# A change to a kernel

A Trainium2 kernel in raw Bass. Each change is traced through the code before it is run; then its result is given, and at the end why.

## The inputs

From the reference program:

~~~python
D_MODEL = 1024
BATCH = 1
SEQ = 256
DEPTH = 1
ATTN_HEADS = 6
ATTN_HEAD_DIM = 64
ATTN_WIDTH = ATTN_HEADS * ATTN_HEAD_DIM
MOBA_BLOCK = 256
MOBA_TOPK = 3
MOBA_QUERY_CHUNK = 64
SSD_HEADS = 6
SSD_HEAD_DIM = 64
SSD_WIDTH = SSD_HEADS * SSD_HEAD_DIM
SSD_GROUPS = 2
SSD_STATE = 128
SSD_CONV = 4
SSD_CHUNK = 128
XBC_WIDTH = SSD_WIDTH + 2 * SSD_GROUPS * SSD_STATE
POOL_WINDOWS = (2, 4, 8, 16)
POOL_GROUPS = len(POOL_WINDOWS)
POOL_GROUP_DIM = 64
POOL_WIDTH = POOL_GROUPS * POOL_GROUP_DIM
MIX_WIDTH = ATTN_WIDTH + SSD_WIDTH + POOL_WIDTH
IN_PROJ_WIDTH = 3 * ATTN_WIDTH + SSD_WIDTH + XBC_WIDTH + SSD_HEADS + POOL_WIDTH
FFN_HIDDEN = ((8 * D_MODEL // 3 + 255) // 256) * 256
NORM_EPS = 1e-6
NEG_INF = -1e30
CTX_LEN = 256
GRID_W = 64
N_HEADS = 8
HEAD_DIM = 64
D_ATTN = N_HEADS * 2 * HEAD_DIM
D_HYENA = D_MODEL
SHORT_CONV = 3
FILTER_EMB = 33
FILTER_ORDER = 64
DECAY_TARGET = 1e-2
FAST_DECAY_PCT = 0.3
SLOW_DECAY_PCT = 1.5
D_FF = 2816
ROPE_THETA = 10000.0
def setup_inputs(seed=0):
    out = dict(first_inputs(seed))
    for name, value in second_inputs(seed + 1).items():
        if name != "x":
            out[name + "_2"] = value
    return out
def setup_inputs(seed=0):
    import zlib
    import numpy as np
    out = dict(_drawn_inputs(seed))
    spreads = {}
    factors = {'conv_b': 3.688,
     'b_ada_2': 3.528,
     'norm_g_2': 4.758,
     'hy_conv_b_2': 8.0,
     'filt_b1_2': 6.502,
     'filt_b2_2': 5.885,
     'filt_b3_2': 4.794,
     'filt_freq_2': 8.0,
     'lambda_k1_2': 8.0,
     'subln_g_2': 8.0}
    for name, (base, spread) in spreads.items():
        noise = np.random.default_rng([zlib.crc32(name.encode()), seed]).standard_normal(out[name].shape)
        drawn = base * np.exp(spread * noise) if base else spread * noise
        out[name] = jnp.asarray(drawn.astype(out[name].dtype))
    for name, factor in factors.items():
        out[name] = (out[name] * factor).astype(out[name].dtype)
    return out
~~~

## The kernel

This version passes the check below. Parts that the changes do not touch are left out, as marked.

~~~python
from contextlib import ExitStack
import numpy as np
import concourse.bass as bass
from concourse import mybir
F32 = mybir.dt.float32
F32R = mybir.dt.float32r
ALU = mybir.AluOpType
ACT = mybir.ActivationFunctionType
AX = mybir.AxisListType
P = 128
D = 1024
KD = D // P
T = 256
# ... lines 14 to 21 left out
HEADS1 = 6
# ... lines 23 to 33 left out
COL, NPAR = {}, 0
# ... lines 35 to 43 left out
def constants():
# ... lines 45 to 60 left out
    axis, half, i = p // 32 % 2, p // 16 % 2, p % 16
# ... lines 62 to 69 left out
    dft[:, 0:2] = np.cos(th).reshape(2, P, T).transpose(1, 0, 2)
    dft[:, 2:4] = np.sin(th).reshape(2, P, T).transpose(1, 0, 2)
    dft[:, 4:6] = (np.cos(th).T / 256).reshape(2, P, T).transpose(1, 0, 2)
    dft[:, 6:8] = (np.sin(th).T / 256).reshape(2, P, T).transpose(1, 0, 2)
# ... lines 74 to 77 left out
    z = np.concatenate([tl, np.cos(f * w), -np.sin(f * w)], axis=-1).astype(np.float32)
    zt = np.zeros((64, T), np.float32)
    zt[:33] = z.T
    deltas = np.linspace(np.log(1e-2) / 1.5, np.log(1e-2) / 0.3, D, dtype=np.float32)
# ... lines 82 to 87 stand in the diff
        self.weights = "in2" if name in IN2 else name.replace("_head", "")
        self.cols, self.body = cols, body
        self.first = IN2.get(name, 0) if first is None else first
        self.trips = slabs // body
        assert self.trips * body == slabs
def plan():
    st = [Stage("in1_head", HEAD_SLABS, body=HEAD_SLABS),
          Stage("in1", N_IN1 - HEAD_SLABS, first=HEAD_SLABS),
          Stage("out1", KD), Stage("up1", 2 * KH), Stage("down1", 2 * KD, kt=KHH, per_out=2),
          Stage("up2", 2 * KH, cols=2 * T), Stage("down2", 2 * KD, kt=KHH, per_out=2, cols=2 * T),
# ... lines 98 to 113 left out
def build(nc, d, out):
    stages, order = plan()
    with ExitStack() as ctx:
        def keep(name, shape, dt=F32):
            return ctx.enter_context(nc.sbuf_tensor(name, shape, dt))
        def place(at, name, shape, dt=F32):
            with ExitStack() as held:
                if at:
                    held.enter_context(nc.sbuf_tensor(f"below_{name}", [P, at // 4], F32))
                return held.enter_context(nc.sbuf_tensor(name, shape, dt))
        names = {}
        def sem(name):
            if name not in names:
                names[name] = ctx.enter_context(nc.semaphore(name))
            return names[name]
        KB = 1024
# ... lines 130 to 151 stand in the diff
        cT = place(22 * KB, "cT", [P, 7, T])
        mixT = place(29 * KB, "mixT", [P, KD, T])
# ... lines 154 to 167 left out
        pools = place(78 * KB, "pools", [P, 6, T])
        yssd = place(84 * KB, "yssd", [P, 3, T])
# ... lines 170 to 176 stand in the diff
        pr1 = place(46 * KB, "pr1", [P, 2, T])
        hh2 = place(0, "hh2", [P, KH, 2 * T], F32R)
# ... lines 179 to 198 left out
        hsd = place(82 * KB, "hsd", [P, 2, 2 * D])
        filt = place(98 * KB, "filt", [64, 5, T])
        zT = place(104 * KB, "zT", [64, T])
        utok = place(66 * KB, "utok", [P, 2, D])
        yre = place(74 * KB, "yre", [P, 2, D])
        yim = place(82 * KB, "yim", [P, 2, D])
# ... lines 205 to 208 left out
        ps = ctx.enter_context(nc.psum_tensor("ps", [P, 8, 512], F32))
        def cc(name, n=1):
            return con[:, CC[name]:CC[name] + n]
# ... lines 212 to 218 stand in the diff
        block = ctx.enter_context(nc.Block())
        def slab(st, i, c):
            return st.s0 + st.body * i + c
        def uses(st, i, oc):
            b = oc % BANKS
            per_trip = len([k for k in range(st.body // st.per_out) if k % BANKS == b])
            return st.uses0[b] + per_trip * i + oc // BANKS
        def ahead(st, i, c):
            if c + HL < st.body:
                return st, i, c + HL
            if isinstance(i, int) and i == st.trips - 1:
                return (st.next, 0, c + HL - st.body) if st.next else None
            return st, i + 1, c + HL - st.body
# ... lines 232 to 238 left out
        def wait(eng, s, n):
            if not (isinstance(n, int) and n <= 0):
                eng.wait_ge(s, n)
        def drained(eng, st):
            for b in range(BANKS):
                wait(eng, bank_free[b], st.uses1[b])
        SPLIT = [m for m in NORMS if m[:3] in ("mix", "ffn", "pre", "mod")]
        UPDATE = [m for m in NORMS if m not in SPLIT]
        def norm_of(m):
            x, c = slice(0, T), slice(T, 2 * T)
            src, cols = xT, (c if m[-2:] == "2c" else x)
            if m[:4] == "post":
                src, cols = proj, (c if m == "post_mix2" else cols)
            gain = {"mix1": lambda k: pc("norm_mix", k), "ffn1": lambda k: pc("norm_ffn", k),
                    "final1": lambda k: pc("norm_final", k)}.get(m)
            if gain is None:
                row = ["pre2x", "pre2c", "post2x", "post2c", "mod2x", "mod2c", "post_mix2", "pre3",
                       "post3"].index(m)
                gain = lambda k: gmod[:, row, k:k + 1]
            q = {"pre2": 0, "mod2": 3, "pre3": 6}.get(m[:4])
# ... lines 259 to 265 stand in the diff
            sp.dma_start(xT[:, :, 0:T], d["x"]).then_inc(sem("x_landed"), 16)
            sp.dma_start(con[:, :], d["consts"]).then_inc(sem("con_landed"), 16)
            sp.dma_start(par[:, :], d["params"]).then_inc(sem("par_landed"), 16)
            def load(st, i, c):
                r = (st.s0 + c) % RAW
                wait(sp, lo_done, slab(st, i, c) - RAW + 1)
# ... lines 272 to 295 stand in the diff
                    sp.dma_start(rope[:, :, :], d["rope"]).then_inc(sem("rope_landed"), 16)
# ... lines 297 to 308 stand in the diff
        @block.gpsimd
        def _(pool):
# ... lines 311 to 314 left out
            def step(ins):
                nonlocal n
                n += 1
                ins.then_inc(sem("pool_step"), 1)
                pool.wait_ge(sem("pool_step"), n)
            sums = [u1[:, POOL1:POOL1 + 2, :], pools[:, 0:2, :], pools[:, 2:4, :],
                    pools[:, 4:5, :], pools[:, 5:6, :]]
            for lvl in range(4):
# ... lines 323 to 325 left out
                step(pool.tensor_tensor(to[:, :, w:T], a[:, :, w:T], a[:, :, 0:T - w], ALU.add))
                step(pool.tensor_copy(to[:, :, 0:w], a[:, :, 0:w]))
            for g, s in enumerate((pools[0:64, 0, :], pools[64:128, 2, :], pools[0:64, 4, :],
                                   pools[64:128, 5, :])):
                h0, tl = 64 * (g % 2), g // 2
                step(pool.tensor_tensor(s, s, rcount[h0:h0 + 64, tl, :], ALU.mult))
                pool.tensor_tensor(pools[h0:h0 + 64, tl, :], s, u1[h0:h0 + 64, POOL1 + tl, :],
# ... lines 333 to 339 stand in the diff
            def split(st, i, c):
                s, r, h, n = slab(st, i, c), (st.s0 + c) % RAW, (st.s0 + c) % HL, st.kt * P
                lap = (st.s0 + c) // RAW + (i if st.body == RAW else 0)
                act.wait_ge(raw_landed[r], 16 * lap + 16)
                wait(act, slab_used, s - HL + 1)
                act.activation(hi[:, h, 0:n], raw[:, r, 0:n], ACT.Copy).then_inc(hi_done, 1)
            def epilogue(st, i, c):
                oc, col, kind = c // st.per_out, st.body * i + c, st.name
# ... lines 348 to 352 left out
                if kind == "in1_head" or kind == "in1":
                    act.wait_ge(slab_used, n_used)
                    to = u1[:, 16 + c, :] if kind == "in1_head" else u1[:, col, :]
                    act.activation(to, got, ACT.Copy).then_inc(bank_free[b], 1)
                elif kind[:2] == "up":
                    q = c // 2
                    sg, pr, hh = (sg2, pr2, hh2) if st.cols > T else (sg1, pr1, hh1)
                    if c % 2 == 0:
                        act.wait_ge(slab_used, n_used)
                        act.activation(sg[:, q, :], got, ACT.Silu).then_inc(bank_free[b], 1)
# ... lines 363 to 366 left out
                elif kind in ("down2", "down3", "o2"):
# ... lines 368 to 370 left out
                    act.activation(proj[:, j, o:o + st.cols], got, ACT.Copy).then_inc(bank_free[b], 1)
                elif kind[:3] == "hy_" and kind != "hy_out":
# ... lines 373 to 375 left out
                    act.activation(to, got, ACT.Identity,
                                   scale=par[:, bass.ds(COL["hy_w"] + 24 + j, 1)],
# ... lines 378 to 392 left out
            def stage(name):
                st = stages[name]
                def body(i):
# ... lines 396 to 400 left out
                if name[:2] == "up":
                    act.activation(idle[:, 0:1], cc("zero"), ACT.Silu).then_inc(sem("primed"), 1)
                trips(act, st, body)
            def norm(m):
                n = NORMS.index(m)
                src, cols, _, shift = norm_of(m)
                act.activation(sq[:, :, :], src[:, :, cols], ACT.Square).then_inc(sem("sq_ready"), 1)
                act.wait_ge(sem("stat_ready"), n + 1)
                wait(act, sem("rinv_ready"), n)
                act.activation(rtmp[:, :], ps[:, STAT, 0:T], ACT.Sqrt, scale=1.0 / D,
                               bias=cc("eps")).then_inc(sem("root_ready"), 1)
                if m in SPLIT:
                    s = SPLIT.index(m)
                    for k in range(KD):
                        act.wait_ge(sem("xg_ready"), 8 * s + k + 1)
                        act.activation(nh[:, k, cols], xg[:, k, :], ACT.Identity, bias=shift(k))\
                           .then_inc(sem("nh_ready"), 1)
# ... lines 418 to 424 stand in the diff
            act.wait_ge(sem("con_landed"), 16)
            act.wait_ge(sem("par_landed"), 16)
            norm("mix1")
            stage("in1_head")
            stage("in1")
            act.activation(small[0:6, 0:1], pc("a_log")[0:6, :], ACT.Exp).then_inc(sem("a_ready"), 1)
# ... lines 431 to 433 left out
            act.activation(dtA[0:6, 3, :], dtA[0:6, 3, :], ACT.Exp, scale=-1.0).then_inc(sem("dt_step"), 1)
# ... lines 435 to 438 left out
            act.activation(vtok[:, :, :], ps[:, 5:7, 0:384], ACT.Copy).then_inc(sem("vtok_copied"), 1)
# ... lines 440 to 443 left out
            for h in range(HEADS1):
# ... lines 445 to 448 left out
                for qt, (a, b) in enumerate(((0, 128), (128, 384))):
                    act.activation(prob[:, r, a:b], scor[:, r, a:b], ACT.Exp,
                                   bias=small[:, 2 + 2 * h + qt:3 + 2 * h + qt],
                                   accum_out=small[:, 14 + 2 * h + qt:15 + 2 * h + qt])\
                       .then_inc(sem("prob_ready"), 1)
                act.wait_ge(sem("pt_ready"), h + 1)
                act.activation(pT[:, r, :], ps[:, 2 + r, 0:384], ACT.Copy).then_inc(sem("pt_copied"), 1)
# ... lines 456 to 459 left out
            act.activation(cT[:, :, :], cT[:, :, :], ACT.Silu).then_inc(sem("cT_ready"), 1)
            act.activation(u1[:, Z1:Z1 + 3, :], u1[:, Z1:Z1 + 3, :], ACT.Silu).then_inc(sem("z_ready"), 1)
            act.wait_ge(sem("bt_ready"), 1)
            act.activation(btok[:, :, :], ps[:, STAT, 64:320].rearrange("p (g n) -> p g n", g=2),
                           ACT.Copy).then_inc(sem("btok_copied"), 1)
# ... lines 465 to 474 left out
            act.activation(prev[:, :], ps[:, 5, 0:384], ACT.Copy).then_inc(sem("prev_copied"), 1)
            for t in range(2):
                act.wait_ge(sem("pool_ready"), 1)
                act.activation(mixT[:, 6 + t, :], ps[:, 6, t * T:t * T + T], ACT.Copy,
                               scale=pc("pool_scale", t)).then_inc(sem("pool_copied"), 1)
# ... lines 480 to 482 left out
            act.activation(yroot[:, :, :], ps[:, 3:5, 0:T], ACT.Sqrt, scale=1.0 / 192, bias=cc("eps"))\
# ... lines 484 to 487 left out
            act.activation(nh[:, :, 0:T], mixT[:, :, :], ACT.Copy).then_inc(sem("mix_hi"), 1)
            stage("out1")
            drained(act, stages["out1"])
            norm("ffn1")
            stage("up1")
            stage("down1")
# ... lines 494 to 499 stand in the diff
            act.wait_ge(sem("ctx_landed"), 16)
            norm("pre2c")
            stage("up2")
            stage("down2")
            drained(act, stages["down2"])
# ... lines 505 to 515 left out
            def move_head(r):
                act.wait_ge(sem("pt2_ready"), r + 1)
                act.activation(pT2[:, r % 2, :, :], ps[:, 4 + r % 2, :].rearrange("p (k q) -> p k q", k=4),
                               ACT.Copy).then_inc(sem("pt2_copied"), 1)
            def take_out(r):
                act.wait_ge(sem("o2_ready"), r + 1)
                act.activation(otok[:, r, :], ps[:, 6 + r % 2, 0:P], ACT.Copy).then_inc(sem("otok_ready"), 1)
            for r in range(2 * HEADS2):
# ... lines 524 to 526 left out
                for m in range(2):
                    act.activation(p2[:, r % 2, m, :], ps[:, 2 * (r % 2) + m, :], ACT.Exp,
                                   scale=0.125, bias=small[:, 96 + 2 * r + m:97 + 2 * r + m],
                                   accum_out=small[:, 128 + 2 * r + m:129 + 2 * r + m])\
# ... lines 531 to 543 left out
            for g in range(4):
                tt, half = g // 2, g % 2
# ... lines 546 to 550 left out
            for g in range(8):
                to = kre if g < 4 else kim
                ft, half = g % 4 // 2, g % 2
# ... lines 554 to 564 left out
            act.activation(nh[:, :, T:2 * T], yhy[:, :, :], ACT.Copy).then_inc(sem("yhy_hi"), 1)
# ... lines 566 to 568 left out
            act.activation(nh[:, :, 0:T], tT[:, :, :], ACT.Copy).then_inc(sem("t_hi"), 1)
# ... lines 570 to 579 left out
        def _(dve):
            n = 0
            def step(ins):
                nonlocal n
                n += 1
                ins.then_inc(sem("dve_step"), 1)
                return n
            def after(k):
                dve.wait_ge(sem("dve_step"), k)
# ... lines 589 to 593 left out
            def short_taps(c, col, st, b, to):
# ... lines 595 to 600 left out
                dve.scalar_tensor_tensor(to[:, 1:T], ps[:, b, 0:T - 1], w0, to[:, 1:T], ALU.mult,
                                         ALU.add).then_inc(sem("conv_left"), 1)
                dve.wait_ge(sem("conv_left"), done)
                return done, w2
            def epilogue(st, i, c):
                oc, col, kind = c // st.per_out, st.body * i + c, st.name
# ... lines 607 to 616 left out
                elif kind[:3] == "hy_" and kind != "hy_out":
                    to = cvt[:, c, :] if kind == "hy_v" else (u if kind == "hy_x1" else x0)[:, col, :]
                    done, w2 = short_taps(c, (i,), st, b, to)
                    dve.scalar_tensor_tensor(to[:, 0:T - 1], ps[:, b, 1:T], w2, to[:, 0:T - 1],
                                             ALU.mult, ALU.add).then_inc(bank_free[b], 1)
# ... lines 622 to 625 left out
                elif kind in ("k2", "q2"):
# ... lines 627 to 641 left out
                    dve.tensor_tensor(to[:, col, 0:T], same, part, ALU.add).then_inc(sem("rot_done"), 1)
# ... lines 643 to 652 left out
            def stage(name):
                st = stages[name]
                sg, pr, hh, hl = (sg2, pr2, hh2, hl2) if st.cols > T else (sg1, pr1, hh1, hl1)
                def body(i):
                    for c in range(st.body):
# ... lines 658 to 666 left out
                        if name[:2] == "up" and c % 2:
                            dve.wait_ge(sem("hh_done"), pairs_before(name) + 2 * i + q + 1)
                            dve.tensor_tensor(hl[:, 2 * i + q, :], pr[:, q, :],
# ... lines 670 to 676 stand in the diff
                dve.wait_ge(sem("root_ready"), k0 + 1)
                dve.reciprocal(rinv[:, :], rtmp[:, :]).then_inc(sem("rinv_ready"), 1)
# ... lines 679 to 684 left out
                if m in UPDATE:
# ... lines 686 to 690 left out
                    for k in range(KD):
                        after(ks[k])
                        dve.tensor_tensor(xT[:, k, to], xT[:, k, to], xg[:, k, :], ALU.add)\
# ... lines 694 to 699 left out
                for k in range(KD):
                    dve.wait_ge(sem("nh_ready"), 8 * s + k + 1)
                    dve.scalar_tensor_tensor(nl[:, k, cols], xg[:, k, :], shift(k),
                                             nh[:, k, cols].bitcast(F32), ALU.add, ALU.subtract)\
                       .then_inc(sem("nl_ready"), 1)
            dve.memset(small[:, :], 0.0).then_inc(sem("dve_step"), 1)
# ... lines 706 to 711 stand in the diff
            norm("mix1")
            stage("in1_head")
            stage("in1")
            drained(dve, stages["in1"])
            dve.tensor_scalar(dtA[0:6, 2, :], u1[0:6, DT1, :], pc("dt_bias")[0:6, :], None, ALU.add)\
               .then_inc(sem("dt_biased"), 1)
            dve.wait_ge(sem("dt_step"), 3)
            k1 = step(dve.scalar_tensor_tensor(dtA[0:6, 0, :], dtA[0:6, 2, :], 0.0, dtA[0:6, 3, :],
                                               ALU.max, ALU.add))
            after(k1)
# ... lines 722 to 733 left out
            def conv_tile(j):
# ... lines 735 to 737 left out
                for lag in (1, 2, 3):
                    after(k)
                    ins = dve.scalar_tensor_tensor(cT[:, j, lag:T], src[:, 0:T - lag],
                                                   pc("conv_w", 7 * (3 - lag) + j), cT[:, j, lag:T],
                                                   ALU.mult, ALU.add)
                    if lag < 3:
                        k = step(ins)
                ins.then_inc(sem("conv1_done"), 1)
            for h in range(HEADS1):
# ... lines 747 to 750 left out
                dve.scalar_tensor_tensor(scor[:, r, :], ps[:, r, 0:384], 0.125, cc("mask384", 384),
                                         ALU.mult, ALU.add).then_inc(sem("scores_masked"), 1)
                dve.wait_ge(sem("scores_masked"), h + 1)
                for qt, (a, b) in enumerate(((0, 128), (128, 384))):
                    o = 2 + 2 * h + qt
# ... lines 756 to 761 stand in the diff
                after(k)
                for qt, (a, b) in enumerate(((0, 128), (128, 384))):
                    dve.tensor_scalar(prob[:, r, a:b], prob[:, r, a:b],
# ... lines 765 to 770 stand in the diff
            dve.wait_ge(sem("xs_ready"), 1)
            for ch in range(2):
                dve.tensor_tensor(xdt[:, ch, :].rearrange("p (h d) -> p h d", h=6),
                                  ps[:, 5 + ch, 0:384].rearrange("p (h d) -> p h d", h=6),
                                  dtok(ch, 0).unsqueeze(2).broadcast_to([P, 6, 64]), ALU.mult)\
                   .then_inc(sem("xdt_ready"), 1)
            dve.wait_ge(sem("acum_ready"), 1)
            k = step(dve.tensor_copy(small[:, 40:64], ps[:, STAT, 32:56]))
            after(k)
# ... lines 780 to 782 left out
            for j in range(12):
# ... lines 784 to 786 left out
                dve.scalar_tensor_tensor(seg[:, j, :], ps[:, j // 4, (j % 4) * P:(j % 4) * P + P],
                                         small[:, 40 + 6 * ch + h:41 + 6 * ch + h], cc("maskT", P),
                                         ALU.subtract, ALU.add).then_inc(sem("seg_ready"), 1)
# ... lines 790 to 817 left out
            for t, a, b, g in ((0, 0, 128, 0), (1, 0, 64, 0), (1, 64, 128, 1), (2, 0, 128, 1)):
                ins = dve.scalar_tensor_tensor(mixT[a:b, 3 + t, :], yssd[a:b, t, :],
                                               pc("ssd_norm", t)[a:b, :], yrg[a:b, g, :],
                                               ALU.mult, ALU.mult)
                if t < 2:
                    step(ins)
            ins.then_inc(sem("mix_ready"), 1)
            dve.wait_ge(sem("mix_hi"), 1)
            dve.tensor_tensor(nl[:, :, 0:T], mixT[:, :, :], nh[:, :, 0:T].bitcast(F32), ALU.subtract)\
               .then_inc(sem("mix_lo"), 1)
# ... lines 828 to 846 stand in the diff
            after(k)
            stage("down1")
            dve.wait_ge(sem("lam_exp"), 1)
            k = step(dve.tensor_tensor(small[:, 85:86], small[:, 83:84], small[:, 82:83], ALU.subtract))
            after(k)
            k = step(dve.tensor_scalar(small[:, 86:87], small[:, 85:86], LAM_INIT, None, ALU.subtract))
# ... lines 853 to 860 stand in the diff
                norm(m)
            for name in ("hy_x1", "hy_v", "hy_x0"):
                stage(name)
# ... lines 864 to 869 stand in the diff
                if r:
                    dve.wait_ge(sem("pmix_ready"), r)
                o = 128 + 2 * r
                k = step(dve.reciprocal(small[:, 224:226], small[:, o:o + 2]))
                after(k)
                k = step(dve.tensor_tensor(small[:, 226:227], small[:, 225:226], nlam, ALU.mult))
                after(k)
                k = step(dve.tensor_scalar(b, b, small[:, 226:227], None, ALU.mult))
                after(k)
                dve.scalar_tensor_tensor(a, a, small[:, 224:225], b, ALU.mult, ALU.add)\
                   .then_inc(sem("pmix_ready"), 1)
            def square_sum(r):
# ... lines 882 to 884 left out
                dve.tensor_tensor_reduce(out=rtmp[:, 0:P], in0=otok[:, r, :], in1=otok[:, r, :], scale=1.0,
                                         scalar=0.0, op0=ALU.mult, op1=ALU.add,
                                         accum_out=small[:, 192 + r:193 + r]).then_inc(sem("oss_ready"), 1)
# ... lines 888 to 926 left out
            for g in range(8):
                lt, q = g // 4, g % 4
                dve.wait_ge(sem("h_ready"), g + 1)
                ins = dve.tensor_tensor(hfb[:, lt, q * 512:q * 512 + 512], ps[:, g % 4, :],
# ... lines 931 to 948 left out
            for g in range(4):
                ft, half = g // 2, g % 2
# ... lines 951 to 962 left out
                dve.tensor_tensor(yim[:, ft, w], t0, t1, ALU.add).then_inc(sem("yf_ready"), 1)
# ... lines 964 to 998 left out
        def _(pe):
            mm = nc.tensor.matmul
            def dense_token_major(st, i, c):
                h = (st.s0 + c) % HL
                pe.wait_ge(lo_done, slab(st, i, c) + 1)
                for tt in range(4):
                    if c == 0:
                        wait(pe, bank_free[tt], uses(st, i, tt))
# ... lines 1007 to 1014 left out
            def dense(st, i, c, x_hi, x_lo, ready=None):
# ... lines 1016 to 1019 left out
                if part == 0:
                    wait(pe, bank_free[b], uses(st, i, oc))
                for k in range(st.kt):
                    wk = slice(k * P, k * P + P)
                    kk = part * st.kt + k
                    first = part == 0 and k == 0
                    last = part == st.per_out - 1 and k == st.kt - 1
# ... lines 1027 to 1033 left out
            def stage(name, x_hi=nh, x_lo=nl, ready=None):
                st = stages[name]
                def body(i, ready=None):
                    for c in range(st.body):
# ... lines 1038 to 1041 left out
                first = 0
                if ready or st.trips == 1:
                    body(0, ready)
                    first = 1
# ... lines 1046 to 1057 stand in the diff
                wait(pe, sem("root_ready"), n)
                for k in range(KD):
                    o = mm(ps[:, STAT, 0:T], ones, sq[:, k, :], start=(k == 0), stop=(k == KD - 1))
# ... lines 1061 to 1078 stand in the diff
            drained(pe, stages["in1"])
            for tt in range(2):
# ... lines 1081 to 1084 left out
            def scores(h):
# ... lines 1086 to 1089 left out
                mm(ps[:, h % 2, 0:P], q[:, 0:P], k[:, 0:P], start=True, stop=True)
# ... lines 1091 to 1100 left out
            def values(h):
# ... lines 1102 to 1107 left out
                mm(ps[a:a + 64, 5 + t % 2, 0:T], vtok[:, 0, 64 * h:64 * h + 64], pT[:, h % 2, 0:T],
                   start=True, stop=False)
                mm(ps[a:a + 64, 5 + t % 2, P:T], vtok[:, 1, 64 * h:64 * h + 64], pT[:, h % 2, T:3 * P],
# ... lines 1111 to 1113 left out
            for ch in range(2):
                for kind in range(2):
                    o = pe.transpose(ps[:, STAT, 12 * ch + 6 * kind:12 * ch + 6 * kind + 6],
                                     dtA[0:6, kind, ch * P:ch * P + P], ident[0:6, 0:6])
            o.then_inc(sem("dtok_ready"), 1)
# ... lines 1119 to 1130 stand in the diff
                   start=True, stop=True)
            for ch in range(2):
                o = mm(ps[:, STAT, 44 + 6 * ch:50 + 6 * ch], ones, small[:, 166 + 12 * ch:172 + 12 * ch],
                       start=True, stop=True)
            o.then_inc(sem("acum_ready"), 1)
            pe.wait_ge(sem("pt_copied"), HEADS1)
            pe.wait_ge(sem("scores_masked"), HEADS1)
            for b in range(3):
# ... lines 1139 to 1145 stand in the diff
                for j in range(NT1):
                    o = pe.transpose(ps[:, 5 + tt, j * P:j * P + P], cT[:, j, tt * P:tt * P + P], ident)
            o.then_inc(sem("xs_ready"), 1)
            pe.wait_ge(sem("dte_arg"), 1)
            for g in range(2):
                o = pe.transpose(ps[:, STAT, 64 + g * P:64 + g * P + P], cT[:, 3 + g, 0:P], ident)
            o.then_inc(sem("bt_ready"), 1)
            for ch in range(2):
                for g in range(2):
                    w = slice(ch * P, ch * P + P)
# ... lines 1156 to 1162 stand in the diff
            for t in range(2):
                o = mm(ps[:, 6, t * T:t * T + T], poolw[:, t, :], pools[:, t, :], start=True, stop=True)
            o.then_inc(sem("pool_ready"), 1)
            pe.wait_ge(sem("btok_copied"), 1)
            pe.wait_ge(sem("xw_ready"), 1)
            for g in range(2):
# ... lines 1169 to 1175 stand in the diff
            for h in range(HEADS1):
                t, a = h // 2, 64 * (h % 2)
                w = slice(64 * h, 64 * h + 64)
                mm(ps[a:a + 64, t, 0:P], xdt[:, 0, w], seg[:, h, :], start=True, stop=True)
# ... lines 1180 to 1194 stand in the diff
            norm("ffn1")
            normed("ffn1")
            stage("up1")
            pe.wait_ge(sem("hl_done"), KH)
            stage("down1", hh1, hl1)
            pe.wait_ge(sem("lam_prod"), 1)
            mm(ps[:, 5, 0:2], ones[0:64, :], small[0:64, 80:82], start=True, stop=True)\
# ... lines 1202 to 1277 left out
            for g in range(4):
                tt, half = g // 2, g % 2
# ... lines 1280 to 1285 left out
            for g in range(8):
                kind, ft, half = g // 4, g % 4 // 2, g % 2
# ... lines 1288 to 1297 left out
            for g in range(4):
                ft, half = g // 2, g % 2
# ... lines 1300 to 1338 left out
def slabs_of(w):
    k, n = w.shape
    return np.ascontiguousarray(w.reshape(k // P, P, n // P, P).transpose(2, 1, 0, 3)
                                .reshape(n // P, P, k))
# ... lines 1343 to 1346 left out
def half_slabs(w):
    s = slabs_of(w)
    return np.ascontiguousarray(s.reshape(KD, P, 2, KHH * P).transpose(0, 2, 1, 3)
                                .reshape(2 * KD, P, KHH * P))
def tiles(v):
    return v.reshape(-1, P).T
def kernel(**inputs):
# ... lines 1354 to 1369 left out
    put("b_ada", tiles(g["b_ada_2"][0]))
    put("norm_g", tiles(g["norm_g_2"][0]))
# ... lines 1372 to 1388 left out
    def tokens(a):
        return np.ascontiguousarray(a.T.reshape(KD, P, T).transpose(1, 0, 2))
    w_in2 = slabs_of(g["w_in_2"][0])
    v0 = P * IN2["v2"]
    w_in2[IN2["v2"]:IN2["v2"] + 8] = (g["w_in_2"][0][:, v0:v0 + D].reshape(4, 2, P, 2, 512)
# ... lines 1394 to 1402 stand in the diff
        o2=slabs_of(g["w_o_2"][0]), filt_w4=g["filt_w4_2"][0], **constants())
    nc = bacc.Bacc("TRN2", target_bir_lowering=False, num_devices=1)
    d = {n: nc.dram_tensor(f"in_{n}", a.shape, F32, kind="ExternalInput").ap() for n, a in arrays.items()}
    out = nc.dram_tensor("out_xT", (P, KD, T), F32, kind="ExternalOutput").ap()
# ... lines 1407 to 1409 left out
    return y.transpose(2, 1, 0).reshape(1, T, D)
~~~

## The check

Each version is built for the chip and then run in the instruction-level simulator with its race detector on. The run must end, and the outputs must be finite and agree with the reference within bounds. A version can fail by a data race, a semaphore race, a deadlock, NaN or inf, wrong values, a read of memory that it has not written, or a refusal by the build. The simulator fills memory that was never written with NaN and refuses most reads of bytes that still belong to an earlier tile. The race detector takes semaphore waits and drains, with what follows from them, as order. Queue order serves between TensorE's matmuls and transposes, except in the row-tile case below; on another engine it does not order a compute instruction's write after an earlier compute instruction's read, whatever the distance. It also counts as data races, when nothing orders them, two engines on one PSUM bank and 32-partition quadrant, reads included; two matmuls from different row tiles of one tiling mode into one bank and quadrant; and two Pool instructions in which different Q7 cores both read or both write the same 16 partitions, the cores being counted from each operand's start partition. A wait on an engine's compute instruction covers its earlier compute instructions. Most reads of SBUF or PSUM bytes last written under another tensor's name are refused, padding included.

## Change 1, to the kernel above

~~~diff
--- before.py
+++ after.py
@@ -82,6 +82,8 @@
     decay = np.exp(-tl * np.abs(deltas)[None]).astype(np.float32).reshape(2, P, D).transpose(1, 0, 2)
     return dict(consts=c, rcount=rcount, rope=rope, dft=dft, filt_z=zt, decay=np.ascontiguousarray(decay))
 IN2 = {"hy_x0": 0, "hy_x1": 8, "hy_v": 16, "q2": 24, "k2": 32, "v2": 40, "gate2": 48}
+ADA_RIDES = {"in1_head": 4, "in1": 6, "out1": 30, "down1": 34, "up2": 42, "down2": 64}
+ADA_START, ADA_MIXERS, N_ADA_BOTH, N_ADA = 4, (14, 30), 42, 72
 class Stage:
     def __init__(self, name, slabs, kt=KD, per_out=1, cols=T, body=4, first=None):
         self.name, self.slabs, self.kt, self.per_out = name, slabs, kt, per_out
@@ -130,22 +132,21 @@
         xT = keep("xT", [P, KD, 2 * T])
         con = keep("con", [P, NCON])
         par = keep("par", [P, NPAR])
-        mod = keep("mod", [P, 9, KD, 2])
+        mod = keep("mod", [P, 9 * KD, 2])
         gmod = keep("gmod", [P, 9, KD])
         small = keep("small", [P, 256])
-        act_c = keep("act_c", [P, KD, 2])
         idle = keep("idle", [P, 8])
         rinv = keep("rinv", [P, T])
         rtmp = keep("rtmp", [P, T])
         raw = keep("raw", [P, RAW, KHH * P])
         hi = keep("hi", [P, HL, KHH * P], F32R)
         lo = keep("lo", [P, HL, KHH * P], F32R)
+        act_c = place(0, "act_c", [P, KD, 2 * T])
         nl = keep("nl", [P, KD, 2 * T], F32R)
         proj = place(0, "proj", [P, KD, 2 * T])
         decay = place(0, "decay_s", [P, 2, D])
         w4 = place(8 * KB, "w4_s", [64, 2 * D])
         nh = keep("nh", [P, KD, 2 * T], F32R)
-        print("arena", nc.sbuf_bytes_remaining / 1024)
         sq = place(0, "sq", [P, KD, T])
         xg = place(8 * KB, "xg", [P, KD, T])
         u1 = place(0, "u1", [P, N_IN1, T])
@@ -170,7 +171,7 @@
         ysq = place(87 * KB, "ysq", [P, 3, T])
         yroot = place(58 * KB, "yroot", [P, 2, T])
         yrg = place(60 * KB, "yrg", [P, 2, T])
-        ada = place(90 * KB, "ada", [P, 4, KD * P])
+        ada = place(96 * KB, "ada", [P, 2, KD * P])
         hh1 = place(0, "hh1", [P, KH, T], F32R)
         hl1 = place(22 * KB, "hl1", [P, KH, T], F32R)
         sg1 = place(44 * KB, "sg1", [P, 2, T])
@@ -212,7 +213,7 @@
         def pc(name, k=0, n=1):
             return par[:, COL[name] + k:COL[name] + k + n]
         ones, ident, tri = cc("ones", P), cc("ident", P), cc("tri", P)
-        STAT, ADA = 4, 7
+        STAT = 4
         raw_landed = [sem(f"raw_landed{r}") for r in range(RAW)]
         hi_done, lo_done, slab_used = sem("hi_done"), sem("lo_done"), sem("slab_used")
         bank_free = [sem(f"bank_free{b}") for b in range(BANKS)]
@@ -259,7 +260,7 @@
             if q is None:
                 shift = lambda k: cc("zero")
             else:
-                shift = lambda k: mod[:, q, k, (1 if m[-1] == "c" else 0):(2 if m[-1] == "c" else 1)]
+                shift = lambda k: mod[:, 8 * q + k, (1 if m[-1] == "c" else 0):(2 if m[-1] == "c" else 1)]
             return src, cols, gain, shift
         @block.sync
         def _(sp):
@@ -272,24 +273,27 @@
                 sp.dma_start(raw[:, r, 0:st.kt * P], d[st.weights][st.first + st.body * i + c])\
                   .then_inc(raw_landed[r], 16)
             def load_ada(n, r):
-                wait(sp, sem("ada_used"), 4 * n + r - 3)
-                sp.dma_start(ada[:, r, :], d["w_ada"][4 * n + r]).then_inc(sem(f"ada_landed{r}"), 16)
+                wait(sp, sem("ada_used"), n - 1)
+                sp.dma_start(ada[:, r, :], d["w_ada"][n]).then_inc(sem(f"ada_landed{r}"), 16)
+            def load_trip(st, i):
+                for c in range(st.body):
+                    load(st, i, c)
+                    if st.name in ADA_RIDES and c in (1, 3):
+                        load_ada(ADA_RIDES[st.name] + 2 * i + c // 2, c // 2)
             for st in order:
                 if st.name == "in1_head":
-                    for r in range(4):
-                        load_ada(0, r)
-                if st.name == "in1":
-                    for n in (1, 2, 3):
-                        for r in range(4):
-                            load_ada(n, r)
+                    for n in range(ADA_START):
+                        load_ada(n, n % 2)
                 if st.name == "out1":
                     for c in range(st.body):
                         load(st, 0, c)
-                    with sp.Fori(4, 18) as n:
-                        for r in range(4):
-                            load_ada(n, r)
-                    for c in range(st.body):
-                        load(st, 1, c)
+                    first, last = ADA_MIXERS
+                    with sp.Fori(0, (last - first) // 2) as i:
+                        for r in range(2):
+                            load_ada(2 * i + first + r, r)
+                    for r in range(2):
+                        load_ada(last + r, r)
+                    load_trip(st, 1)
                     continue
                 if st.name == "hy_v":
                     sp.wait_ge(slab_used, stages["hy_x1"].s0 + 1)
@@ -297,12 +301,10 @@
                     sp.dma_start(dft[:, :, :], d["dft"]).then_inc(sem("dft_landed"), 16)
                     sp.dma_start(zT[:, :], d["filt_z"]).then_inc(sem("z_landed"), 16)
                 if st.trips == 1:
-                    for c in range(st.body):
-                        load(st, 0, c)
+                    load_trip(st, 0)
                 else:
                     with sp.Fori(0, st.trips) as i:
-                        for c in range(st.body):
-                            load(st, i, c)
+                        load_trip(st, i)
             sp.wait_ge(sem("x_updated"), 8 * len(UPDATE))
             sp.dma_start(out, xT[:, :, 0:T]).then_inc(sem("out_landed"), 16)
             sp.wait_ge(sem("out_landed"), 16)
@@ -333,7 +335,7 @@
                                    ALU.subtract).then_inc(sem("pool_in_ready"), 1)
         @block.scalar
         def _(act):
-            act.dma_start(act_c[:, :, :], d["cvec"]).then_inc(sem("c_landed"), 16)
+            act.dma_start(act_c[:, :, T:2 * T], d["cvec"]).then_inc(sem("c_landed"), 16)
             act.dma_start(rcount[:, :, :], d["rcount"]).then_inc(sem("rcount_landed"), 16)
             act.dma_start(poolw[:, :, :], d["pool_w"]).then_inc(sem("poolw_landed"), 16)
             act.dma_start(xT[:, :, T:2 * T], d["ctx"]).then_inc(sem("ctx_landed"), 16)
@@ -418,7 +420,8 @@
             def updated(m):
                 act.wait_ge(sem("x_updated"), 8 * (UPDATE.index(m) + 1))
             act.wait_ge(sem("c_landed"), 16)
-            act.activation(act_c[:, :, :], act_c[:, :, :], ACT.Silu).then_inc(sem("c_ready"), 1)
+            act.activation(act_c[:, :, T:2 * T], act_c[:, :, T:2 * T], ACT.Silu)\
+               .then_inc(sem("c_ready"), 1)
             split(order[0], 0, 0)
             split(order[0], 0, 1)
             act.wait_ge(sem("x_landed"), 16)
@@ -494,6 +497,8 @@
             drained(act, stages["down1"])
             act.wait_ge(sem("lam_dots"), 1)
             act.activation(small[:, 82:84], ps[:, 5, 0:2], ACT.Exp).then_inc(sem("lam_exp"), 1)
+            act.activation(ps[:, 5:7, :].rearrange("p b (k n) -> p (b k) n", k=2), act_c[:, 0:4, T:2 * T],
+                           ACT.Copy).then_inc(sem("c_moved"), 1)
             norm("final1")
             updated("final1")
             norm("pre2x")
@@ -670,7 +675,24 @@
                                               hh[:, 2 * i + q, :].bitcast(F32), ALU.subtract)\
                                .then_inc(sem("hl_done"), 1)
                         epilogue(st, i, c)
+                        if name in ADA_RIDES and c in (1, 3):
+                            modulation(ADA_RIDES[name] + 2 * i + c // 2, c // 2,
+                                       ADA_RIDES[name] < N_ADA_BOTH)
                 trips(dve, st, body)
+            def modulation(n, r, both):
+                dve.wait_ge(sem(f"ada_landed{r}"), 8 * (n - r) + 16)
+                w = ada[:, r, :].rearrange("p (k n) -> p k n", k=4)
+                def total(s, c, waste):
+                    return dve.scalar_tensor_tensor(waste, w, 1.0, c, ALU.mult, ALU.mult,
+                                                    accum_out=mod[:, bass.ds(n, 1), s])
+                if both:
+                    total(0, act_c[:, 0:4, T:2 * T], proj[:, 0:4, T:2 * T])\
+                        .then_inc(sem("mod_x_summed"), 1)
+                    dve.wait_ge(sem("mod_x_summed"), n + 1)
+                    total(1, act_c[:, 4:8, T:2 * T], w).then_inc(sem("ada_used"), 1)
+                else:
+                    total(0, ps[:, 5:7, :].rearrange("p b (k n) -> p (b k) n", k=2), w)\
+                        .then_inc(sem("ada_used"), 1)
             def norm(m):
                 k0 = NORMS.index(m)
                 src, cols, gain, shift = norm_of(m)
@@ -706,6 +728,9 @@
             n = 1
             split(order[0], 0, 0)
             split(order[0], 0, 1)
+            dve.wait_ge(sem("c_ready"), 1)
+            for n in range(ADA_START):
+                modulation(n, n % 2, True)
             dve.wait_ge(sem("x_landed"), 16)
             dve.wait_ge(sem("par_landed"), 16)
             dve.wait_ge(sem("con_landed"), 16)
@@ -756,6 +781,8 @@
                     dve.tensor_reduce(small[:, o:o + 1], scor[:, r, a:b], AX.X, ALU.max, negate=True)\
                        .then_inc(sem("nmax_ready"), 1)
                 conv_tile(h)
+                for r2 in range(2):
+                    modulation(ADA_MIXERS[0] + 2 * h + r2, r2, True)
                 dve.wait_ge(sem("prob_ready"), 2 * h + 2)
                 o = 14 + 2 * h
                 k = step(dve.reciprocal(small[:, o + 12:o + 14], small[:, o:o + 2]))
@@ -765,6 +792,8 @@
                                       small[:, o + 12 + qt:o + 13 + qt], None, ALU.mult)\
                        .then_inc(sem("prob_scaled"), 1)
             conv_tile(6)
+            for n in range(ADA_MIXERS[0] + 2 * HEADS1, ADA_MIXERS[1]):
+                modulation(n, n % 2, True)
             def dtok(ch, kind):
                 o = 160 + 12 * ch + 6 * kind
                 return small[:, o:o + 6]
@@ -828,19 +857,6 @@
             stage("out1")
             norm("ffn1")
             stage("up1")
-            dve.wait_ge(sem("ada_used"), 72)
-            k = step(dve.tensor_tensor(mod[:, :, :, :].rearrange("p q k s -> p (q k) s"),
-                                       ps[:, ADA, 0:144].rearrange("p (n s) -> p n s", s=2),
-                                       pc("b_ada", 0, 72).unsqueeze(2).broadcast_to([P, 72, 2]), ALU.add))
-            after(k)
-            def gn(r):
-                return pc("norm_g", 8 * r, 8)
-            for row, q, s, g, kind in ((0, 1, 0, 0, "scale"), (1, 1, 1, 0, "scale"), (2, 2, 0, 1, "half"),
-                                       (3, 2, 1, 1, "half"), (4, 4, 0, 2, "scale"), (5, 4, 1, 2, "scale"),
-                                       (6, 5, 0, 3, "gate"), (7, 7, 0, 4, "scale"), (8, 8, 0, 5, "half")):
-                k = step(dve.scalar_tensor_tensor(
-                    gmod[:, row, :], mod[:, q, :, s], {"scale": 1.0, "half": 0.5, "gate": 1.0}[kind],
-                    gn(g), ALU.add if kind == "scale" else ALU.mult, ALU.mult))
             dve.tensor_tensor(small[0:64, 80:82], pc("lam_q", 0, 2)[0:64, :], pc("lam_k", 0, 2)[0:64, :],
                               ALU.mult).then_inc(sem("lam_prod"), 1)
             k = step(dve.tensor_scalar(small[:, 84:85], pc("subln"), 1.0 - LAM_INIT, None, ALU.mult))
@@ -853,8 +869,22 @@
             after(k)
             nlam = small[:, 86:87]
             norm("final1")
+            def gains(rows):
+                for row, q, s, g, kind in rows:
+                    k = step(dve.scalar_tensor_tensor(
+                        gmod[:, row, :], mod[:, 8 * q:8 * q + 8, s], {"scale": 1.0, "half": 0.5, "gate": 1.0}[kind],
+                        pc("norm_g", 8 * g, 8), ALU.add if kind == "scale" else ALU.mult, ALU.mult))
+                after(k)
+            dve.wait_ge(sem("ada_used"), N_ADA_BOTH)
+            k = step(dve.tensor_tensor(mod[:, 0:N_ADA_BOTH, :], mod[:, 0:N_ADA_BOTH, :],
+                                       pc("b_ada", 0, N_ADA_BOTH).unsqueeze(2).broadcast_to([P, N_ADA_BOTH, 2]),
+                                       ALU.add))
+            after(k)
+            gains([(0, 1, 0, 0, "scale"), (1, 1, 1, 0, "scale"), (2, 2, 0, 1, "half"), (3, 2, 1, 1, "half"),
+                   (4, 4, 0, 2, "scale"), (5, 4, 1, 2, "scale")])
             norm("pre2x")
             norm("pre2c")
+            dve.wait_ge(sem("c_moved"), 1)
             stage("up2")
             stage("down2")
             for m in ("post2x", "post2c", "mod2x", "mod2c"):
@@ -864,6 +894,11 @@
             dve.wait_ge(sem("rope_landed"), 16)
             for name in ("k2", "q2", "v2", "gate2"):
                 stage(name)
+            dve.wait_ge(sem("ada_used"), N_ADA)
+            k = step(dve.tensor_tensor(mod[:, N_ADA_BOTH:N_ADA, 0], mod[:, N_ADA_BOTH:N_ADA, 0],
+                                       pc("b_ada", N_ADA_BOTH, N_ADA - N_ADA_BOTH), ALU.add))
+            after(k)
+            gains([(6, 5, 0, 3, "gate"), (7, 7, 0, 4, "scale"), (8, 8, 0, 5, "half")])
             def mix_maps(r):
                 a, b = p2[:, r % 2, 0, :], p2[:, r % 2, 1, :]
                 dve.wait_ge(sem("prob2_ready"), 2 * r + 2)
@@ -1046,12 +1081,6 @@
                 if first < st.trips:
                     with pe.Fori(first, st.trips) as i:
                         body(i)
-            def modulation(n, r):
-                pe.wait_ge(sem(f"ada_landed{r}"), 16 * n + 16)
-                for k in range(KD):
-                    m = mm(ps[:, ADA, bass.ds(8 * n + 2 * r, 2)], ada[:, r, k * P:k * P + P], act_c[:, k, :],
-                           start=(k == 0), stop=(k == KD - 1))
-                m.then_inc(sem("ada_used"), 1)
             def norm(m):
                 n = NORMS.index(m)
                 pe.wait_ge(sem("sq_ready"), n + 1)
@@ -1061,18 +1090,8 @@
                 o.then_inc(sem("stat_ready"), 1)
             def normed(m):
                 pe.wait_ge(sem("nl_ready"), 8 * (SPLIT.index(m) + 1))
-            filled = 0
-            def fill(quads):
-                nonlocal filled
-                for n in range(filled, filled + quads):
-                    for r in range(4):
-                        modulation(n, r)
-                filled += quads
-            pe.wait_ge(sem("c_ready"), 1)
-            fill(1)
             pe.wait_ge(sem("con_landed"), 16)
             norm("mix1")
-            fill(2)
             normed("mix1")
             stage("in1_head")
             stage("in1")
@@ -1119,12 +1138,10 @@
             for h in range(HEADS1):
                 if h + 1 < HEADS1:
                     scores(h + 1)
-                fill(1)
                 turn_probs(h)
                 if h >= 1:
                     values(h - 1)
             values(HEADS1 - 1)
-            fill(1)
             pe.wait_ge(sem("triA_ready"), 12)
             for ch in range(2):
                 mm(ps[:, STAT, 32 + 6 * ch:38 + 6 * ch], tri, small[:, 166 + 12 * ch:172 + 12 * ch],
@@ -1139,7 +1156,6 @@
                 o = mm(ps[:, b, :], ones, triA[:, 4 * b:4 * b + 4, :].rearrange("p a n -> p (a n)"),
                        start=True, stop=True)
             o.then_inc(sem("arow_ready"), 1)
-            fill(1)
             pe.wait_ge(sem("cT_ready"), 1)
             pe.wait_ge(sem("o1_copied"), 3)
             for tt in range(2):
@@ -1156,7 +1172,6 @@
                     o = mm(ps[:, 3, (2 * ch + g) * P:(2 * ch + g) * P + P], cT[:, 3 + g, w],
                            cT[:, 5 + g, w], start=True, stop=True)
             o.then_inc(sem("g_ready"), 1)
-            fill(2)
             pe.wait_ge(sem("pool_in_ready"), 4)
             pe.wait_ge(sem("poolw_landed"), 16)
             pe.wait_ge(sem("xdt_ready"), 2)
@@ -1169,7 +1184,6 @@
                 o = mm(ps[:, 5, 192 * g:192 * g + 192], btok[:, g, :], xw[:, 192 * g:192 * g + 192],
                        start=True, stop=True)
             o.then_inc(sem("prev_ready"), 1)
-            fill(2)
             pe.wait_ge(sem("prev_copied"), 1)
             pe.wait_ge(sem("m_ready"), 4)
             pe.wait_ge(sem("ce_ready"), 2)
@@ -1180,15 +1194,12 @@
                 mm(ps[a:a + 64, t, P:T], xdt[:, 1, w], seg[:, 6 + h, :], start=True, stop=False)
                 o = mm(ps[a:a + 64, t, P:T], prev[:, w], CE[:, h, :], start=False, stop=True)
             o.then_inc(sem("y1_ready"), 1)
-            fill(1)
             pe.wait_ge(sem("ysq_ready"), 1)
             mm(ps[:, 3, 0:T], ones, ysq[:, 0, :], start=True, stop=False)
             mm(ps[:, 3, 0:T], ones[0:64, :], ysq[0:64, 1, :], start=False, stop=True)
             mm(ps[:, STAT, 0:T], ones, ysq[:, 2, :], start=True, stop=False)
             mm(ps[:, STAT, 0:T], ones[64:128, :], ysq[64:128, 1, :], start=False, stop=True)\
                 .then_inc(sem("ystat_ready"), 1)
-            fill(2)
-            assert filled == 18
             pe.wait_ge(sem("mix_lo"), 1)
             stage("out1")
             pe.wait_ge(sem("yroot_ready"), 1)
@@ -1394,9 +1405,10 @@
                                       .transpose(3, 0, 2, 1, 4).reshape(8, P, D))
     arrays = dict(
         x=tokens(g["x"][0]), ctx=tokens(g["ctx_2"][0]), params=params, pool_w=pool_w,
-        cvec=np.ascontiguousarray(np.stack([tiles(g["c_2"][0]), tiles(g["c_ctx_2"])], axis=2)),
+        cvec=np.tile(np.stack([g["c_2"][0], g["c_ctx_2"]]).reshape(1, KD, T), (P, 1, 1)),
         in1=in1, out1=slabs_of(g["w_out"][0]), up1=pair_slabs(g["w_gate_up"][0]),
-        down1=half_slabs(g["w_down"][0]), w_ada=slabs_of(g["w_ada_2"][0]),
+        down1=half_slabs(g["w_down"][0]),
+        w_ada=np.ascontiguousarray(g["w_ada_2"][0].T).reshape(72, P, D),
         up2=pair_slabs(g["w_ff_in_2"][0, 0]), down2=half_slabs(g["w_ff_out_2"][0, 0]),
         up3=pair_slabs(g["w_ff_in_2"][0, 1]), down3=half_slabs(g["w_ff_out_2"][0, 1]),
         in2=w_in2, hy_out=slabs_of(g["w_hy_out_2"][0]), da_out=slabs_of(g["w_da_out_2"][0]),
~~~

### Trace

1. Hunks in diff order.
 - Constants: `ADA_RIDES`, `ADA_START = 4`, `ADA_MIXERS = (14, 30)`, counts 42 and 72.
 - Allocation: `mod` becomes [P, 72, 2]. `act_c` becomes [P, 8, 512], placed just before `nl`, so on `nl`'s bytes. `ada` shrinks from 4 slots to 2 and moves from 90 KB to 96 KB of the arena. The `ADA` bank constant goes.
 - `norm_of`: `mod` index `8 * q + k`.
 - Sync queue: `load_ada(n, r)` now waits `ada_used >= n - 1`. `load_trip` mixes ada loads among slab loads. Four loads precede `in1_head`, and the mixer loop covers 14 to 29.
 - ACT: `cvec` DMA and Silu on `act_c[:, :, T:2 * T]`; a copy into PSUM banks 5 and 6 with `c_moved`.
 - DVE: `modulation` (`mod_x_summed`, `ada_used`), calls at the start, in stages and in the mixers; `gains` split in two; wait on `c_moved`.
 - PE: `modulation`, `fill` and the `c_ready` wait removed.
 - Host: `cvec` tiled over partitions, `w_ada` transposed to 72 tiles of [P, 1024].

2. Does `act_c` on `nl`'s bytes lose data? Both have shape [P, 8, 512], and `place(0, ...)` is called immediately before `nl = keep(...)`. The used half `T:2 * T` is `nl`'s context half, first written in `norm("pre2c")`. The DVE reads end before `dve.wait_ge(sem("ada_used"), N_ADA_BOTH)`. The ACT copy carrying `c_moved` precedes ACT's pre2c `nh_ready` increments, and DVE waits on `nh_ready` before each `nl` write. The context half of `nl` is rewritten under its own name before use. Closed on the printed lines.

3. Is the throwaway output `proj[:, 0:4, T:2 * T]` safe? `proj` is placed just before `nh`, so it covers `nh`'s context half, which `pre2c` fills later. `dve.wait_ge(sem("mod_x_summed"), n + 1)` separates consecutive writes to it, and it also separates the first sum's read of `w` from the second sum's write to `w`. Modulations 42 to 71 write `w` instead, so `up2` and `down2` leave `proj` and `nh` alone. Closed.

4. Do the tile numbers join up?
 - Start 0 to 3; `in1_head` rides at c = 1 and 3 give 4 and 5.
 - `in1`: `u1[:, 16 + c, :]` for the head shows that `in1` has 16 slabs, so 4 trips give 6 to 13.
 - Mixers: h = 0 gives 14, 15; h = 5 gives 24, 25; the tail gives 26 to 29.
 - `out1`: 8 slabs, 2 trips, 30 to 33. `down1`: 16 slabs, 4 trips, 34 to 41.
 - `up2`: FFN width 2816 gives 44 slabs, 11 trips, 42 to 63. `down2`: 64 to 71.
 The sync side issues the same numbers, with 30 and 31 loaded ahead of `load_trip(st, 1)`. The landed count `8 * (n - r) + 16` is 16 for n = 0 and 1, 32 for n = 2 and 3, and 576 for n = 70 and 71. Closed.

5. Is each slot load correctly guarded? The previous tile in slot n % 2 is n - 2, and its completion takes `ada_used` to n - 1. The guard is exact. For n = 0 the count is -1 and for n = 1 it is 0, so `wait` skips both. For n = 2 the wait is `ada_used >= 1`, and for n = 3 it is 2. Who raises `ada_used` that early? Only `modulation(0, ...)` and `modulation(1, ...)` on DVE.

6. Can those run before the sync queue needs them? On the sync queue, in `in1_head`:
 `for n in range(ADA_START): load_ada(n, n % 2)`
 comes before `load_trip(st, 0)`, hence before `load(st, 0, 0)`. Before it are only the x, consts and params DMAs. The queue therefore stops at n = 2 with no weight slab requested.
 On DVE the start reads `split(order[0], 0, 0)`, `split(order[0], 0, 1)`, then `dve.wait_ge(sem("c_ready"), 1)`, then the modulations. DVE's `split` body is left out, but it makes the `lo` slab from `raw` and `hi`, so it needs slab 0 landed and rounded.
 On ACT, `split` shows `act.wait_ge(raw_landed[r], 16 * lap + 16)` before `hi_done` is incremented; for slab 0 that is `raw_landed[0] >= 16`.
 The stage list starts with `in1_head`, and `norm("mix1")` followed by `stage("in1_head")` opens both engines' work, so `order[0]` is that stage.
 The cycle: sync waits for `ada_used >= 1`; DVE's `modulation(0)` sits behind its slab 0 split; that split needs ACT's `hi_done`; ACT waits for `raw_landed[0]`; slab 0's DMA sits behind the sync wait. The removed code had four slots and its first four loads had counts -3 to 0, none of which waited. No other printed line loads slab 0. This is a hang at the kernel's start, on every schedule.

7. Does the loop variable do harm? In DVE's block, `step` uses `nonlocal n` as the count of `dve_step`. The memset increments it once and `n = 1` records that. The added `for n in range(ADA_START):` sits in the same scope and leaves n = 3. The next `step` returns 4 while its own increment takes the semaphore only to 2. In the printed mixer head, `k1 = step(...)` followed by `after(k1)` then waits for a count two above what was incremented. The later `for n in range(ADA_MIXERS[0] + 2 * HEADS1, ADA_MIXERS[1])` sets n to 29, shifting it again. `dve_step` is raised on DVE by instructions that lie behind the wait, so this too is a hang, independent of step 6.

8. Are the rides themselves safe from a sync cycle? In `in1` trip i, the load of 7 + 2i needs modulation 5 + 2i, done at c = 3 of the previous trip, while DVE splits two slabs ahead. At c = 2 the split of slab (i + 1, 0) needs only that load to have passed. Closed; the trouble is confined to the start and the counter.

9. New operands. The ACT copy writes fp32 to PSUM, and the later DVE sums take one tensor from PSUM and one from SBUF. The Trainium skill's PSUM page allows at most one PSUM tensor input for a VectorE instruction, and that holds. Banks 5 and 6 must stay unused through `up2` and `down2`; `BANKS` is left out, so that is not settled here. The [P, 1] accumulator slice of `mod` fits one value per partition, and nothing printed refuses it.

10. Weighing. The ada aliasing, numbering and slot guards hold. Two certain hangs remain: first the start cycle among sync, DVE and ACT at the load of tile 2, then the overwritten `n` in DVE's step counter. Both need no particular timing, and the first comes before any compute on weights. The forecast is a deadlock.

Verdict before the run: it deadlocks (chance of passing: 2 in 100).

### Result

The version deadlocked.

~~~text
DeadlockException: Deadlock detected!
simulate(): machine quiescent with 41 timeline(s) still parked — deadlock:
  core 0 I-1027: parked on SemWait { wait: SyncWait { sync_type: semaphore, id: 107, ant_name: Some("bank_free0"), wait_mode: sem_ge_imm, wait_value: Some(6), wait_reg: None }, receive_overhead_ns: 8 }
  core 0 I-1066: parked on SemWait { wait: SyncWait { sync_type: semaphore, id: 100, ant_name: Some("raw_landed0"), wait_mode: sem_ge_imm, wait_value: Some(16), wait_reg: None }, receive_overhead_ns: 8 }
  core 0 I-2551: parked on SemWait { wait: SyncWait { sync_type: semaphore, id: 104, ant_name: Some("hi_done"), wait_mode: sem_ge_imm, wait_value: Some(1), wait_reg: None }, receive_overhead_ns: 7 }
  core 0 I-4735: parked on SemWait { wait: SyncWait { sync_type: semaphore, id: 129, ant_name: Some("sq_ready"), wait_mode: sem_ge_imm, wait_value: Some(1), wait_reg: None }, receive_overhead_ns: 29 }
[cut]
~~~

## Trying a fix

Step 6: `raw_landed0` at 16 is ACT's first split, `hi_done` at 1 DVE's; the cut part would show sync's `ada_used`. Moving the modulations ahead of DVE's splits breaks it. Step 7's counter is renamed twice; ACT's copy gets the missing wait after its bank 5 read.

~~~diff
--- before.py
+++ after.py
@@ -498,4 +498,5 @@
             act.wait_ge(sem("lam_dots"), 1)
             act.activation(small[:, 82:84], ps[:, 5, 0:2], ACT.Exp).then_inc(sem("lam_exp"), 1)
+            act.wait_ge(sem("lam_exp"), 1)
             act.activation(ps[:, 5:7, :].rearrange("p b (k n) -> p (b k) n", k=2), act_c[:, 0:4, T:2 * T],
                            ACT.Copy).then_inc(sem("c_moved"), 1)
@@ -727,9 +728,9 @@
             dve.memset(small[:, :], 0.0).then_inc(sem("dve_step"), 1)
             n = 1
+            dve.wait_ge(sem("c_ready"), 1)
+            for ada_n in range(ADA_START):
+                modulation(ada_n, ada_n % 2, True)
             split(order[0], 0, 0)
             split(order[0], 0, 1)
-            dve.wait_ge(sem("c_ready"), 1)
-            for n in range(ADA_START):
-                modulation(n, n % 2, True)
             dve.wait_ge(sem("x_landed"), 16)
             dve.wait_ge(sem("par_landed"), 16)
@@ -793,6 +794,6 @@
                        .then_inc(sem("prob_scaled"), 1)
             conv_tile(6)
-            for n in range(ADA_MIXERS[0] + 2 * HEADS1, ADA_MIXERS[1]):
-                modulation(n, n % 2, True)
+            for ada_n in range(ADA_MIXERS[0] + 2 * HEADS1, ADA_MIXERS[1]):
+                modulation(ada_n, ada_n % 2, True)
             def dtok(ch, kind):
                 o = 160 + 12 * ch + 6 * kind
~~~

The first four sums now need only `c_ready`, which ACT raises before its splits, and tiles 0 to 3, so sync reaches slab 0. `n` again counts only steps. The added ACT wait is on an earlier ACT instruction and cannot hang. The remaining risk lies in what the deadlock hid: the arena from 96 KB during `up2`, PSUM banks 5 and 6, and the accumulator's form. Chance of passing: 70 in 100.

The patched version passed the check.

The pass confirms the order of `c_ready`, modulations and splits. It cures the hang and keeps two slots; DVE's first splits give up starting before the modulations. Neither the renames nor the ACT wait was run alone, nor the patched version on a chip. "The first four sums" is false: `both` is True, so four modulations make eight sums. "Step 7's counter is renamed twice" is false too: two loop variables are renamed, and the counter keeps the name `n`. Naming sync's `ada_used` in the cut part, and DVE's left-out `split`, was a guess.

## Why change 1 failed

The rule comes from the code: an engine cannot pass a wait whose increment lies behind that wait in the chain. Before the change, four `ada` slots let the first four loads go without waiting, so weight slabs followed them freely. A chip would hang too; the Trainium skill's page on debugging hangs lists unsatisfiable semaphore waits as a cause. Not run on a chip.

The trace in hindsight. The forecast was right. Step 6 decided it: the wait of 1 at tile 2, met before any slab load, and the removed counts -3 to 0, all recount.

Step 7's second hang was not run: the first stopped the program, and the patched version renames both loop variables.

Step 3's "`up2` and `down2` leave `proj` and `nh` alone" holds only for the modulations in those stages: ACT's `down2` epilogue writes `proj`, which lies on `nh`'s bytes.

Step 8's "two slabs ahead" rests on `HL`, left out. Step 9's doubt over banks 5 and 6 rests on `BANKS`, also left out; the patched version keeps both banks and passes, which settles it for this check.

Step 9 missed a fault on printed lines. ACT reads `ps[:, 5, 0:2]` for `lam_exp`, and its next instruction writes `ps[:, 5:7, :]` with no wait between. By the check's rule, queue order on ACT does not order that write after the read, so it counts as a data race, and step 8's "the trouble is confined to the start and the counter" is too narrow. The deadlock came first, so no run showed the race; the patched version waits on `lam_exp` between the two.

To carry over. When a change cuts a buffer's slots, recount which early loads now wait, and check that the consumer, before it frees a slot, does not wait, directly or through another engine, for a load queued behind them. In Python builders, check also that a new loop variable does not overwrite a counter in the same scope.
